# A change to a kernel

A Trainium2 kernel in Tile. Each change is traced through the code before it is run; then its result is given, and at the end why.

## The inputs

From the reference program:

~~~python
D_MODEL = 1024
BATCH = 1
SEQ = 512
DEPTH = 1
PLE_DIM = 256
D_POOL = 512
POOL_WINDOWS = (2, 4, 8, 16)
N_POOL_GROUPS = len(POOL_WINDOWS)
POOL_GROUP = D_POOL // N_POOL_GROUPS
D_ATTN = D_MODEL - D_POOL
N_HEADS = 8
HEAD_DIM = D_ATTN // N_HEADS
MOBA_BLOCK = 256
MOBA_TOPK = 3
Q_CHUNK = 32
NUM_BUCKETS = 32
MAX_DISTANCE = 128
D_FF = 2816
CONV_WIDTH = 3
EPS = 1e-6
D_IN = D_POOL + 3 * D_ATTN
kernel_name = "hybrid_pool_moba_convffn_block"
_drawn_inputs = setup_inputs
def setup_inputs(seed: int = 0) -> dict:
    key = jax.random.key(seed)
    ks = jax.random.split(key, 20)
    f32 = jnp.float32
    nrm = lambda k, shape, s: jax.random.normal(k, shape, f32) * s
    gain = lambda k: 1.0 + nrm(k, (DEPTH, D_MODEL), 0.05)
    return {
        "x": nrm(ks[0], (BATCH, SEQ, D_MODEL), 1.0),
        "p": nrm(ks[1], (DEPTH, BATCH, SEQ, PLE_DIM), 1.0),
        "rel_bias": nrm(ks[2], (NUM_BUCKETS, N_HEADS), 0.5),
        "g_mix_pre": gain(ks[3]),
        "g_mix_post": gain(ks[4]),
        "g_ffn_pre": gain(ks[5]),
        "g_ffn_post": gain(ks[6]),
        "w_in": nrm(ks[7], (DEPTH, D_MODEL, D_IN), D_MODEL ** -0.5),
        "w_pool": nrm(ks[8], (DEPTH, N_POOL_GROUPS, POOL_GROUP, POOL_GROUP), POOL_GROUP ** -0.5),
        "pool_scale": 1.0 + nrm(ks[9], (DEPTH, D_POOL), 0.1),
        "w_out": nrm(ks[10], (DEPTH, D_MODEL, D_MODEL), D_MODEL ** -0.5),
        "w_up": nrm(ks[11], (DEPTH, D_MODEL, 2 * D_FF), D_MODEL ** -0.5),
        "conv_w": nrm(ks[12], (DEPTH, CONV_WIDTH, D_FF), CONV_WIDTH ** -0.5),
        "conv_b": nrm(ks[13], (DEPTH, D_FF), 0.02),
        "w_down": nrm(ks[14], (DEPTH, D_FF, D_MODEL), D_FF ** -0.5),
        "w_ple": nrm(ks[15], (DEPTH, PLE_DIM, D_MODEL), PLE_DIM ** -0.5),
        "w_ple_gate": nrm(ks[16], (DEPTH, D_MODEL, D_MODEL), D_MODEL ** -0.5),
    }
def setup_inputs(seed=0):
    import zlib
    import numpy as np
    out = dict(_drawn_inputs(seed))
    spreads = {}
    factors = {'conv_b': 5.198}
    for name, (base, spread) in spreads.items():
        noise = np.random.default_rng([zlib.crc32(name.encode()), seed]).standard_normal(out[name].shape)
        drawn = base * np.exp(spread * noise) if base else spread * noise
        out[name] = __import__('jax').numpy.asarray(drawn.astype(out[name].dtype))
    for name, factor in factors.items():
        out[name] = (out[name] * factor).astype(out[name].dtype)
    return out
~~~

## The kernel

This version passes the check below.

~~~python
import math
from contextlib import ExitStack
import numpy as np
import concourse.bass as bass
import concourse.tile as tile
from concourse import mybir
from concourse._compat import with_exitstack
from concourse.masks import make_identity
F32 = mybir.dt.float32
F32R = mybir.dt.float32r
AF = mybir.ActivationFunctionType
ALU = mybir.AluOpType
PSUM = bass.MemoryType.PSUM
DRAM = bass.MemoryType.DRAM
P = 128
S = 512
D = 1024
NT = S // P
KD = D // P
PLE = 256
H = 8
DH = 64
FF = 2816
NF = FF // P
EPS = 1e-6
VW = 640
MASKED = 3.0e38
GELU_C = math.sqrt(2.0 / math.pi)
GELU_A = 0.044715
class _Weights:
    RAW, PAIRS = 2, 6
    def __init__(self, nc, pool):
        self.nc, self.pool = nc, pool
        self.chunks, self.raw, self.pairs = [], {}, {}
        self.loaded = self.split = self.used = 0
    def cols(self, w, col):
        self.chunks.append((w[:, col:col + 256].rearrange("(k p) c -> p k c", p=P), 2))
    def rows(self, w, k0, n, col, width):
        src = w[k0 * P:(k0 + n) * P, col:col + width]
        self.chunks.append((src.rearrange("(k p) c -> p k c", p=P), 1))
    def load(self, between=None):
        c = self.loaded
        src, _ = self.chunks[c]
        raw = self.pool.tile([P, 2048], F32, tag="raw", name=f"raw{c}", bufs=self.RAW)
        self.raw[c] = raw.rearrange("p (a b) -> p a b", a=src.shape[1])
        n = 2 if c < 2 else 1
        step = src.shape[1] // n
        for i in range(n):
            part = slice(i * step, (i + 1) * step)
            self.nc.sync.dma_start(self.raw[c][:, part, :], src[:, part, :])
            if between is not None:
                between(i)
        self.loaded += 1
    def ahead(self, n):
        while self.split < min(self.used + n, 2 * len(self.chunks)):
            c, s = divmod(self.split, 2)
            while self.loaded <= c:
                self.load()
            raw, axis = self.raw[c], self.chunks[c][1]
            half = raw.shape[axis] // 2
            part = slice(s * half, (s + 1) * half)
            view = raw[:, part, :] if axis == 1 else raw[:, :, part]
            pair = []
            for kind in "hl":
                t = self.pool.tile([P, 1024], F32R, tag="w" + kind, name=f"w{kind}{self.split}", bufs=self.PAIRS)
                pair.append(t.rearrange("p (a b) -> p a b", a=view.shape[1]))
            self.nc.scalar.copy(pair[0], view)
            self.nc.vector.tensor_sub(pair[1], view, pair[0].bitcast(F32))
            self.pairs[self.split] = pair
            self.split += 1
            if s == 1:
                del self.raw[c]
                while self.loaded < min(c + 1 + self.RAW, len(self.chunks)):
                    self.load()
    def take(self):
        self.ahead(1)
        self.used += 1
        return self.pairs.pop(self.used - 1)
@with_exitstack
def hybrid_layer(ctx, tc, x, p, rel_bias, g_mix_pre, g_mix_post, g_ffn_pre, g_ffn_post, w_in, w_pool,
                 pool_scale, w_out, w_up, conv_w, conv_b, w_down, w_ple, w_ple_gate, onehot, out):
    nc = tc.nc
    act, dve, pool, pe, sp = nc.scalar, nc.vector, nc.gpsimd, nc.tensor, nc.sync
    const = ctx.enter_context(tc.tile_pool(name="const", bufs=1))
    small = ctx.enter_context(tc.tile_pool(name="small", bufs=6))
    keep = ctx.enter_context(tc.tile_pool(name="keep", bufs=1))
    wts = ctx.enter_context(tc.tile_pool(name="wts", bufs=1))
    psum = ctx.enter_context(tc.tile_pool(name="psum", bufs=1, space=PSUM))
    dram = ctx.enter_context(tc.tile_pool(name="dram", bufs=1, space=DRAM))
    banks = {"mm": 2, "s": 3, "pt": 3}
    def bank(name, tag="mm"):
        return psum.tile([P, 512], F32, tag=tag, name=name, bufs=banks[tag])
    W = _Weights(nc, wts)
    for k0 in (0, 4):
        W.rows(w_in, k0, 4, 1536, 512)
    W.cols(w_in, 512)
    W.cols(w_in, 1024)
    W.cols(w_in, 0)
    W.cols(w_in, 768)
    W.cols(w_in, 1280)
    W.cols(w_in, 256)
    for n in range(2):
        for k0 in (0, 4):
            W.rows(w_out, k0, 4, 512 * n, 512)
    for fb in range(NF // 2):
        W.cols(w_up, 256 * fb)
        W.cols(w_up, FF + 256 * fb)
        if fb == 0:
            W.rows(w_ple, 0, 2, 0, D)
    for _ in range(2):
        for fb in range(NF // 2):
            W.rows(w_down, 2 * fb, 2, 0, D)
    for n in range(2):
        for k0 in (0, 4):
            W.rows(w_ple_gate, k0, 4, 512 * n, 512)
    def mm3(o, st, mv, first, last):
        pe.matmul(o, st[1], mv[0], start=first, stop=False)
        pe.matmul(o, st[0], mv[1], start=False, stop=False)
        pe.matmul(o, st[0], mv[0], start=False, stop=last)
    def split(pair, src):
        act.copy(pair[0], src)
        dve.tensor_sub(pair[1], src, pair[0].bitcast(F32))
    ident = const.tile([P, P], F32, name="ident")
    make_identity(nc, ident)
    cols = const.tile([P, 4 * NF + 4], F32, name="cols")
    cw = cols[:, :4 * NF].rearrange("p (w f) -> p w f", w=4)
    pscale = cols[:, 4 * NF:]
    mhalf = const.tile([P, 1], F32, name="mhalf")
    pool.memset(mhalf, -0.5)
    def gains(pl, g, name):
        t = pl.tile([P, D], F32, name=name)
        pool.dma_start(t, bass.AP(tensor=g.tensor, offset=g.offset, ap=[[0, P], [1, D]]))
        return t
    def mean_square(src, junk, name):
        ms = small.tile([P, 1], F32, tag="ms", name=name)
        act.activation(junk, src, AF.Square, scale=D ** -0.5, accum_out=ms)
        return ms
    def rstd_of(ms, name, add=EPS):
        r = small.tile([P, 1], F32, tag="rstd", name=name)
        pool.tensor_scalar(r, ms, add, None, op0=ALU.add)
        pool.tensor_tensor(out=r, in0=r, in1=mhalf, op=ALU.pow)
        return r
    hT = [keep.tile([P, NT, KD, P], F32R, name=f"hT{i}") for i in range(2)]
    def put_transposed(t, src, tag):
        for c in range(2):
            ps = bank(f"tr{t}_{c}", tag)
            for k in range(4):
                pe.transpose(ps[:, k * P:(k + 1) * P], src[:, (4 * c + k) * P:(4 * c + k + 1) * P], ident)
            split([q[:, t, 4 * c:4 * c + 4] for q in hT], ps.rearrange("p (k q) -> p k q", k=4))
    def h_moving(k, half=None):
        part = slice(0, NT) if half is None else slice(2 * half, 2 * half + 2)
        return [q[:, part, k, :] for q in hT]
    def h_stationary(t, k):
        return [q[:, t, k, :] for q in hT]
    def token_product(o, t, subs, ks, first, last, st):
        for k in ks:
            mm3(o, st(t, k), [q[:, k % 2, :] for q in subs[k // 2]], first and k == ks[0], last and k == ks[-1])
    ph1 = ExitStack()
    yt_pool = ph1.enter_context(tc.tile_pool(name="yt", bufs=1, side="right"))
    yT = [yt_pool.tile([P, KD, S], F32R, name=f"yT{i}") for i in range(2)]
    at = ExitStack()
    ap_ = at.enter_context(tc.tile_pool(name="attn", bufs=1, reuse_waits="tile"))
    V = ap_.tile([P, NT, H // 2, 2, 2, DH], F32R, name="V")
    early_ctx = ExitStack()
    early = early_ctx.enter_context(tc.tile_pool(name="early", bufs=1))
    ones = early.tile([1, P], F32, name="ones")
    pool.memset(ones, 1.0)
    g_row = early.tile([1, D], F32, name="g_row")
    xs = [early.tile([P, D], F32, name=f"xa{t}") for t in range(NT)]
    def load_x(t):
        sp.dma_start(xs[t], x[t * P:(t + 1) * P, :])
    sp.dma_start(g_row, bass.AP(tensor=g_mix_pre.tensor, offset=g_mix_pre.offset, ap=[[0, 1], [1, D]]))
    load_x(0)
    W.load(lambda i: load_x(1) if i == 1 else None)
    W.load(lambda i: load_x(2) if i == 1 else None)
    load_x(3)
    oh = early.tile([32, VW], F32, name="oh")
    pool.dma_start(oh, onehot)
    rb = early.tile([32, H], F32, name="rb")
    pool.dma_start(rb, rel_bias)
    W.load()
    rows = early.tile([4 * NF + 4, P], F32, name="rows")
    sp.dma_start(rows[:3 * NF], conv_w.rearrange("w (f p) -> (w f) p", p=P))
    sp.dma_start(rows[3 * NF:4 * NF], conv_b.rearrange("(f p) -> f p", p=P))
    sp.dma_start(rows[4 * NF:], pool_scale.rearrange("(g p) -> g p", p=P))
    idle = bank("idle", "mm")
    def busy(n):
        for _ in range(n):
            pe.transpose(idle[:, :P], ident, ident)
    busy(8)
    g_ps = [bank(f"g_pre{c}", "s") for c in range(2)]
    for c in range(2):
        pe.matmul(g_ps[c], ones, g_row[:, c * 512:(c + 1) * 512], start=True, stop=True)
    busy(5)
    hn = {}
    def first_norm(t):
        hn[t] = early.tile([P, D], F32, tag="hn", name=f"hn{t}", bufs=2)
        r = rstd_of(mean_square(xs[t], hn[t], f"msx{t}"), f"rx{t}")
        for c in range(2):
            part = slice(c * 512, (c + 1) * 512)
            dve.scalar_tensor_tensor(hn[t][:, part], xs[t][:, part], r, g_ps[c], op0=ALU.mult, op1=ALU.mult)
    vps = {}
    def keep_values(t):
        v = vps[t].rearrange("p (g e d) -> p g e d", e=2, d=DH)
        for e in range(2):
            split((V[:, t, :, e, e, :], V[:, t, :, e, 1 - e, :]), v[:, :, e, :])
    def value_part(t, ks, first, last):
        if first:
            vps[t] = bank(f"v{t}")
        token_product(vps[t], t, vsub, ks, first, last, h_stationary)
    vsub = []
    first_norm(0)
    W.ahead(1)
    put_transposed(0, hn[0], "pt")
    vb = early.tile([H, VW], F32, name="vb")
    vb_ps = [bank("vb0", "s"), bank("vb1", "pt")]
    for c in range(2):
        pe.matmul(vb_ps[c][:H, :VW // 2], rb, oh[:, c * VW // 2:(c + 1) * VW // 2], start=True, stop=True)
    W.ahead(2)
    first_norm(1)
    vsub += [W.take() for _ in range(2)]
    value_part(0, range(4), True, False)
    vsub += [W.take() for _ in range(2)]
    first_norm(2)
    put_transposed(1, hn[1], "pt")
    for c in range(2):
        act.mul(vb[:, c * VW // 2:(c + 1) * VW // 2], vb_ps[c][:H, :VW // 2], -1.0)
    pool.memset(vb[:, S:], MASKED)
    value_part(0, range(4, KD), False, True)
    first_norm(3)
    put_transposed(2, hn[2], "pt")
    keep_values(0)
    value_part(1, range(KD), True, True)
    scr = dram.tile([H, P, VW], F32, name="scr")
    sp.dma_start(scr, vb[:, None, :].to_broadcast([H, P, VW]))
    T = {}
    def load_bias(hp):
        T[hp] = ap_.tile([P, 2, S], F32, tag="T", name=f"T{hp}", bufs=2)
        sp.dma_start(T[hp], bass.AP(tensor=scr.tensor, offset=scr.offset + 2 * hp * P * VW + 127,
                                    ap=[[VW - 1, P], [P * VW, 2], [1, S]]))
    load_bias(0)
    load_bias(1)
    put_transposed(3, hn[3], "pt")
    ps = bank("rows", "pt")
    pe.transpose(ps[:, :4 * NF + 4], rows, ident[:4 * NF + 4, :4 * NF + 4])
    act.copy(cols, ps[:, :4 * NF + 4])
    W.ahead(2)
    keep_values(1)
    value_part(2, range(KD), True, True)
    keep_values(2)
    value_part(3, range(KD), True, True)
    keep_values(3)
    early_ctx.close()
    ap2 = at.enter_context(tc.tile_pool(name="attn2", bufs=1, reuse_waits="tile"))
    wpool = ap2.tile([P, S], F32, tag="t", name="wpool", bufs=1).rearrange("p (g d) -> p g d", g=4)
    sp.dma_start(wpool, w_pool.rearrange("g c d -> c g d"))
    wp = [ap2.tile([P, 4, P], F32R, name=f"wp{i}") for i in range(2)]
    inv_count = ap2.tile([P, 16], F32, name="inv_count")
    pool.iota(inv_count, pattern=[[1, 16]], base=1, channel_multiplier=0, allow_small_or_imprecise_dtypes=True)
    dve.reciprocal(inv_count, inv_count)
    ub = [ap2.tile([P, 16 + S], F32, name=f"u{i}") for i in range(3)]
    for u in ub:
        pool.memset(u[:, :16], 0.0)
    def project(name, tag="mm", n=3):
        w = W.take()
        ps = bank(name, tag)
        for k in range(KD):
            mm3(ps, [q[:, k, :] for q in w], h_moving(k), k == 0, k == KD - 1)
        W.ahead(n)
        return ps
    Q, KH, KL, L = {}, {}, {}, {}
    halves = (slice(0, DH), slice(DH, P))
    def query(hp):
        ps = project(f"q{hp}")
        for e in range(2):
            h, own = 2 * hp + e, halves[e]
            Q[h] = ap2.tile([P, S], F32R, tag=f"Q{e}", name=f"Q{h}", bufs=2)
            act.mul(Q[h][own, :], ps[own, :], -(DH ** -0.5))
            dve.scalar_tensor_tensor(Q[h][halves[1 - e], :], ps[own, :], -(DH ** -0.5), Q[h][own, :].bitcast(F32),
                                     op0=ALU.mult, op1=ALU.subtract)
    def key(hp):
        ps = project(f"k{hp}")
        KL[hp] = ap2.tile([P, S], F32R, tag="KL", name=f"KL{hp}", bufs=2)
        for e in range(2):
            h, own = 2 * hp + e, halves[e]
            KH[h] = ap2.tile([P, S], F32R, tag=f"KH{e}", name=f"KH{h}", bufs=2)
            act.copy(KH[h][own, :], ps[own, :])
            act.copy(KH[h][halves[1 - e], :], ps[own, :])
            dve.tensor_sub(KL[hp][own, :], ps[own, :], KH[h][own, :].bitcast(F32))
    place = {3: (0, 0, 768), 2: (1, 0, 384), 1: (2, 0, 128), 0: (2, 256, 0)}
    def scores(h):
        hp, e = divmod(h, 2)
        own = halves[e]
        bk = [bank(f"s{h}_{b}", "s") for b in range(3)]
        for i, (b, c, _) in place.items():
            q, n = slice(i * P, (i + 1) * P), max(i + 1, 2) * P
            pe.matmul(bk[b][:, c:c + n], Q[h][:, q], KH[h][:, :n], start=True, stop=False)
            pe.matmul(bk[b][:, c:c + n], Q[h][own, q], KL[hp][own, :n], start=False, stop=True)
        L[h] = ap2.tile([P, 1280], F32, tag="L", name=f"L{h}", bufs=1)
        m = small.tile([P, 12], F32, tag="m", name=f"m{h}", bufs=2)
        for i, (b, c, o) in place.items():
            n = (i + 1) * P
            l = L[h][:, o:o + n]
            dve.tensor_tensor_reduce(out=l, in0=bk[b][:, c:c + n], in1=T[hp][:, e, S - n:], scale=1.0, scalar=MASKED,
                                     op0=ALU.add, op1=ALU.min, accum_out=m[:, i:i + 1])
            act.activation(l, l, AF.Exp, bias=m[:, i:i + 1], scale=-1.0, accum_out=m[:, 4 + i:5 + i])
        if e and hp < 2:
            load_bias(hp + 2)
        dve.reciprocal(m[:, 8:], m[:, 4:8])
        for i, (b, c, o) in place.items():
            l = L[h][:, o:o + (i + 1) * P]
            dve.tensor_scalar_mul(l, l, m[:, 8 + i:9 + i])
    PT = [ap2.tile([P, 1408], F32R, name=f"PT{i}") for i in range(2)]
    pool.memset(ub[0], 0.0)
    for q in PT:
        act.copy(q[:, :P], ub[0][:, :P])
    groups = (((0, 0), (0, 1), (0, 2), (0, 3)), ((1, 1), (1, 2), (1, 3)), ((2, 2), (2, 3), (3, 3)))
    def transposes(h):
        at_ = P
        for b, blocks in enumerate(groups):
            ps = bank(f"pt{h}_{b}", "pt")
            for c, (j, i) in enumerate(blocks):
                o = place[i][2] + j * P
                pe.transpose(ps[:, c * P:(c + 1) * P], L[h][:, o:o + P], ident)
            n = len(blocks) * P
            split([q[:, at_:at_ + n] for q in PT], ps[:, :n])
            at_ += n
    def moving(q, j):
        if j < 3:
            o = (P, P + 512, P + 896)[j]
            return q[:, o:o + (NT - j) * P]
        return q.rearrange("p (a b) -> p a b", b=P)[:, 0::10, :]
    def values(h):
        hp, e = divmod(h, 2)
        ps = bank(f"o{h}")
        for j in range(NT):
            o = ps[:, min(j, 2) * P:]
            if j == 3:
                o = o.rearrange("p (a b) -> p a b", b=P)
            w = V[:, j, hp, e].rearrange("p a d -> p (a d)")
            for c in (1, 0):
                pe.matmul(o, w, moving(PT[c], j), start=j == 0 and c == 1, stop=j == NT - 1 and c == 0)
        rows = slice(e * DH, (e + 1) * DH)
        other = slice((1 - e) * DH, (2 - e) * DH)
        hi, lo = (q[rows, 4 + hp, :] for q in yT)
        t = ap2.tile([P, S], F32, tag="t", name=f"t{h}", bufs=1)
        act.copy(t[rows, :], ps[other, :])
        act.copy(hi, ps[rows, :])
        dve.tensor_sub(ps[rows, :], ps[rows, :], hi.bitcast(F32))
        dve.tensor_add(lo, ps[rows, :], t[rows, :])
    pooled = {}
    def pool_in(g):
        w = 2 << g
        ps = project(f"u{g}", n=4 if g == 3 else 3)
        act.copy(ub[0][:, 16:], ps)
        src = ub[0]
        for lvl in range(g + 1):
            nxt = ub[1 + lvl % 2]
            pool.tensor_tensor(out=nxt[:, 16:], in0=src[:, 16:], in1=src[:, 16 - (1 << lvl):16 + S - (1 << lvl)],
                               op=ALU.add)
            src = nxt
        pool.tensor_tensor(out=src[:, 16:16 + w], in0=src[:, 16:16 + w], in1=inv_count[:, :w], op=ALU.mult)
        pool.tensor_scalar(src[:, 16 + w:], src[:, 16 + w:], 1.0 / w, None, op0=ALU.mult)
        pooled[g] = ap2.tile([P, S], F32, tag="pd", name=f"pd{g}", bufs=1)
        pool.tensor_tensor(out=pooled[g], in0=src[:, 16:], in1=ub[0][:, 16:], op=ALU.subtract)
    def pool_mid(g):
        src = pooled[g]
        pooled[g] = [ap2.tile([P, S], F32R, tag=f"p{i}", name=f"p{i}_{g}", bufs=1) for i in range(2)]
        split(pooled[g], src)
    def pool_out(g, tag="mm"):
        mp = bank(f"mix{g}", tag)
        mm3(mp, [q[:, g, :] for q in wp], pooled[g], True, True)
        act.mul(yT[0][:, g, :], mp, pscale[:, g:g + 1])
        dve.scalar_tensor_tensor(yT[1][:, g, :], mp, pscale[:, g:g + 1], yT[0][:, g, :].bitcast(F32),
                                 op0=ALU.mult, op1=ALU.subtract)
    def y_stationary(t, k):
        return [q[:, k, t * P:(t + 1) * P] for q in yT]
    yb = {}
    part = (4, 5, 0, 1, 6)
    query(0)
    query(1)
    key(0)
    key(1)
    split(wp, wpool)
    scores(0)
    fills = {0: [lambda: pool_in(0)], 1: [lambda: pool_in(1)],
             2: [lambda: query(2), lambda: pool_out(0)],
             3: [lambda: query(3), lambda: key(2), lambda: pool_out(1)],
             4: [lambda: key(3)], 5: [lambda: pool_in(2)],
             6: [lambda: pool_in(3)]}
    after = {0: lambda: pool_mid(0), 1: lambda: pool_mid(1), 5: lambda: pool_mid(2)}
    wo = []
    def out_part(t, n, ks, first, last):
        if not wo:
            wo.extend(W.take() for _ in range(4))
        if first:
            yb[t, n] = bank(f"y{t}_{n}", "mm" if t == 0 else "s")
        token_product(yb[t, n], t, wo, ks, first, last, y_stationary)
    fills[7] = [lambda: out_part(0, 0, part, True, False)]
    for h in range(H):
        for f in fills[h]:
            f()
        if h:
            values(h - 1)
            if h - 1 in after:
                after[h - 1]()
        transposes(h)
        if h < H - 1:
            scores(h + 1)
    out_part(1, 0, part, True, False)
    pool_out(2, "pt")
    values(H - 1)
    pool_mid(3)
    out_part(2, 0, part, True, False)
    pool_out(3, "pt")
    out_part(3, 0, part, True, False)
    at.close()
    res = ctx.enter_context(tc.tile_pool(name="res", bufs=1, reuse_waits="tile"))
    X = [res.tile([P, D], F32, name=f"x{t}") for t in range(NT)]
    E = res.tile([P, NT, D], F32, name="ple")
    op_ = ph1.enter_context(tc.tile_pool(name="outp", bufs=1, side="right", reuse_waits="tile"))
    g_post = gains(op_, g_mix_post, "g_mix_post")
    g_pre = gains(op_, g_ffn_pre, "g_ffn_pre")
    for t in range(NT):
        pool.dma_start(X[t], x[t * P:(t + 1) * P, :])
    pT = [res.tile([P, 2, S], F32R, name=f"pT{i}") for i in range(2)]
    pin = op_.tile([P, NT, PLE], F32, name="pin")
    pool.dma_start(pin, p.rearrange("(t q) c -> q t c", q=P))
    ya = [op_.tile([P, D], F32, tag="ya", name=f"ya{t}", bufs=4) for t in range(NT)]
    s0 = []
    for t in range(NT):
        out_part(t, 0, (2, 3, 7), False, True)
        if t == NT - 1:
            wo = [W.take() for _ in range(4)]
            W.ahead(1)
        junk = op_.tile([P, D], F32, tag="hn", name=f"junk{t}", bufs=2)
        ms = mean_square(yb[t, 0], junk[:, :512], f"msy{t}_0")
        s = op_.tile([P, 1], F32, tag="s0", name=f"s0_{t}", bufs=NT)
        pool.tensor_scalar(s, ms, EPS, None, op0=ALU.add)
        s0.append(s)
        dve.tensor_mul(ya[t][:, :512], yb[t, 0], g_post[:, :512])
        if t < NT - 1:
            W.ahead(2)
    def second_norm(t, n=0):
        hn = op_.tile([P, D], F32, tag="hn", name=f"h2n{t}", bufs=2)
        ms = mean_square(yb[t, 1], hn[:, :512], f"msy{t}_1")
        dve.tensor_mul(ya[t][:, 512:], yb[t, 1], g_post[:, 512:])
        r = rstd_of(ms, f"ry{t}", s0[t])
        dve.scalar_tensor_tensor(X[t], ya[t], r, X[t], op0=ALU.mult, op1=ALU.add)
        if t:
            put_transposed(t - 1, h2[t - 1], "pt")
        ms = mean_square(X[t], hn, f"msh{t}")
        dve.tensor_mul(ya[t], X[t], g_pre)
        r = rstd_of(ms, f"rh{t}")
        W.ahead(n)
        dve.tensor_scalar_mul(hn, ya[t], r)
        h2.append(hn)
    h2 = []
    low, high = range(4), range(4, KD)
    first = []
    def up_half(i, half):
        w, ps = first[i]
        for k in range(KD):
            mm3(ps[:, half * 256:(half + 1) * 256], [q[:, k, :] for q in w], h_moving(k, half), k == 0, k == KD - 1)
    def up_part(i):
        first.append((W.take(), bank(f"up{i}", "mm" if i < 2 else "s")))
        up_half(i, 0)
    out_part(0, 1, range(KD), True, True)
    for k in range(2):
        ps = bank(f"trp{k}", "pt")
        for t in range(NT):
            pe.transpose(ps[:, t * P:(t + 1) * P], pin[:, t, k * P:(k + 1) * P], ident)
        split([q[:, k, :] for q in pT], ps)
    W.ahead(2)
    second_norm(0)
    out_part(1, 1, range(KD), True, True)
    out_part(2, 1, low, True, False)
    second_norm(1)
    out_part(2, 1, high, False, True)
    out_part(3, 1, low, True, False)
    second_norm(2)
    out_part(3, 1, high, False, True)
    W.ahead(3)
    up_part(0)
    second_norm(3, 3)
    up_part(1)
    up_part(2)
    put_transposed(3, h2[3], "pt")
    W.ahead(2)
    up_part(3)
    c_ = {}
    def gate_post(f, pg):
        c0 = cp.tile([P, S], F32, tag="c0", name=f"c0_{f}", bufs=3)
        act.activation(c0, pg, AF.Identity, bias=cw[:, 3, f:f + 1], scale=cw[:, 2, f:f + 1])
        dve.scalar_tensor_tensor(c0[:, 1:], pg[:, :S - 1], cw[:, 1, f:f + 1], c0[:, 1:], op0=ALU.mult, op1=ALU.add)
        dve.scalar_tensor_tensor(c0[:, 2:], pg[:, :S - 2], cw[:, 0, f:f + 1], c0[:, 2:], op0=ALU.mult, op1=ALU.add)
        c_[f] = c0
        return lambda: gelu(f)
    def gelu(f):
        c0 = c_[f]
        sq = cp.tile([P, S], F32, tag="sq", name=f"sq_{f}")
        act.square(sq, c0)
        dve.tensor_scalar(sq, sq, GELU_A * GELU_C, GELU_C, op0=ALU.mult, op1=ALU.add)
        dve.tensor_mul(sq, sq, c0)
        act.activation(sq, sq, AF.Tanh)
        dve.scalar_tensor_tensor(c0, sq, 1.0, c0, op0=ALU.add, op1=ALU.mult)
    def value_post(f, pv):
        dve.scalar_tensor_tensor(M[:, f, :], c_.pop(f), 0.5, pv, op0=ALU.mult, op1=ALU.mult)
    ph1.close()
    late = ExitStack()
    lp = late.enter_context(tc.tile_pool(name="late", bufs=1, reuse_waits="tile"))
    M = lp.tile([P, NF, S], F32, name="M")
    dn_ctx = ExitStack()
    dp = dn_ctx.enter_context(tc.tile_pool(name="down", bufs=2, side="right", reuse_waits="tile"))
    g_post = gains(dp, g_ffn_post, "g_ffn_post")
    m_ = {}
    def m_split(i):
        if i < 2 * NF and i not in m_:
            pair, f = divmod(i, NF)
            m_[i] = [dp.tile([P, 2 * P], F32R, tag=f"m{c}", name=f"m{c}_{i}", bufs=3) for c in "hl"]
            split(m_[i], M[:, f, 2 * pair * P:2 * (pair + 1) * P])
    cp_ctx = ExitStack()
    cp = cp_ctx.enter_context(tc.tile_pool(name="conv", bufs=2, side="right", reuse_waits="tile"))
    rest = lambda: None
    for i, (post, f) in enumerate(((gate_post, 0), (gate_post, 1), (value_post, 0), (value_post, 1))):
        up_half(i, 1)
        W.ahead(min(3 + i, 5))
        more = post(f, first[i][1])
        rest()
        rest = more or (lambda: None)
    we = [W.take() for _ in range(2)]
    def embedding(t, n):
        ps = bank(f"e{t}_{n}", "pt")
        for k in range(2):
            mm3(ps, [q[:, k, t * P:(t + 1) * P] for q in pT], [q[:, 0, n * 512:(n + 1) * 512] for q in we[k]],
                k == 0, k == 1)
        act.copy(E[:, t, n * 512:(n + 1) * 512], ps)
    tags = ("mm", "s", "mm", "s", "s")
    u = 0
    for fb in range(1, NF // 2):
        for post in (gate_post, value_post):
            for f in (2 * fb, 2 * fb + 1):
                ps = project(f"{post.__name__[:4]}{f}", tags[u % 5])
                rest()
                rest = post(f, ps) or (lambda: None)
                if f == NF - 1 and post is gate_post:
                    for c in range(3):
                        m_split(c)
                if u < 4:
                    embedding(u, 0)
                    embedding(u, 1)
                u += 1
    cp_ctx.close()
    zp = dn_ctx.enter_context(tc.tile_pool(name="down2", bufs=2, side="right", reuse_waits="tile"))
    def third_norm(t, acc):
        z = zp.tile([P, D], F32, tag="z", name=f"z{t}")
        ms = [mean_square(acc[n], z[:, n * 512:(n + 1) * 512], f"msd{t}_{n}") for n in range(2)]
        yield
        s = small.tile([P, 1], F32, tag="s1", name=f"s1_{t}")
        pool.tensor_scalar(s, ms[0], EPS, None, op0=ALU.add)
        r = rstd_of(ms[1], f"rd{t}", s)
        for n in range(2):
            dve.tensor_mul(z[:, n * 512:(n + 1) * 512], acc[n], g_post[:, n * 512:(n + 1) * 512])
            yield
        dve.scalar_tensor_tensor(X[t], z, r, X[t], op0=ALU.mult, op1=ALU.add)
        yield
        put_transposed(t, X[t], "mm" if t == 0 else "s")
        yield
    def steps(gens):
        for g in gens:
            yield from g
    todo = iter(())
    for pair in range(2):
        t0 = 2 * pair
        tg = ("mm", "mm", "s", "s") if pair == 0 else ("s", "pt", "pt", "pt")
        acc = [[bank(f"d{t0 + a}_{n}", tg[2 * a + n]) for n in range(2)] for a in range(2)]
        for f in range(NF):
            i = pair * NF + f
            for c in range(3):
                m_split(i + c)
            w = W.take()
            m = m_.pop(i)
            m_[i] = None
            for a in range(2):
                for n in range(2):
                    mm3(acc[a][n], [q[:, a * P:(a + 1) * P] for q in m], [q[:, 0, n * 512:(n + 1) * 512] for q in w],
                        f == 0, f == NF - 1)
            W.ahead(4)
            next(todo, None)
        todo = steps([third_norm(t0 + a, acc[a]) for a in range(2)])
    late.close()
    gp = dn_ctx.enter_context(tc.tile_pool(name="gatep", bufs=3, side="right", reuse_waits="tile"))
    def gate_out(t, c0, width, ps):
        cols = slice(c0, c0 + width)
        sg = gp.tile([P, width], F32, tag="sg", name=f"sg{t}_{c0}")
        act.activation(sg, ps, AF.Sigmoid)
        dve.tensor_mul(sg, sg, E[:, t, cols])
        dve.tensor_add(sg, sg, X[t][:, cols])
        sp.dma_start(out[t * P:(t + 1) * P, cols], sg)
    for _ in range(4):
        next(todo)
    wq = [W.take() for _ in range(4)]
    for n in range(2):
        for t in range(NT):
            if n and t == NT - 1:
                for c in range(0, 512, 256):
                    ps = bank(f"g{t}_{n}_{c}")
                    sub = [[q[:, :, c:c + 256] for q in w] for w in wq]
                    token_product(ps[:, c:c + 256], t, sub, range(KD), True, True, h_stationary)
                    gate_out(t, n * 512 + c, 256, ps[:, c:c + 256])
                continue
            ps = bank(f"g{t}_{n}")
            token_product(ps, t, wq, range(KD), True, True, h_stationary)
            if n == 0 and t < 2:
                next(todo)
                if t == 0:
                    for _ in range(4):
                        next(todo)
            if n == 0 and t == NT - 1:
                wq = [W.take() for _ in range(4)]
            elif n == 0 and t:
                W.ahead(2)
            gate_out(t, n * 512, 512, ps)
    dn_ctx.close()
def _bias_onehot():
    n = np.arange(S - 1, -1, -1)
    nf = np.maximum(n, 1).astype(np.float32)
    large = 16 + (np.log(nf / np.float32(16)) / np.float32(math.log(8.0)) * np.float32(16)).astype(np.int32)
    bucket = np.where(n < 16, n, np.minimum(large, 31))
    oh = np.zeros((32, VW), np.float32)
    oh[bucket, np.arange(S)] = 1.0
    return oh
_INS = ["x", "p", "rel_bias", "g_mix_pre", "g_mix_post", "g_ffn_pre", "g_ffn_post", "w_in", "w_pool",
        "pool_scale", "w_out", "w_up", "conv_w", "conv_b", "w_down", "w_ple", "w_ple_gate"]
_LEAD = {"x": 1, "p": 2, "rel_bias": 0}
def kernel(**inputs):
    import concourse.bacc as bacc
    from concourse.bass_utils import run_bass_kernel_spmd
    nc = bacc.Bacc("TRN2", target_bir_lowering=False, num_devices=1)
    arrays, args = {}, []
    def add(name, a):
        arrays[f"in_{name}"] = a
        args.append(nc.dram_tensor(f"in_{name}", a.shape, mybir.dt.from_np(a.dtype), kind="ExternalInput").ap())
    for name in _INS:
        a = np.ascontiguousarray(inputs[name])
        add(name, a.reshape(a.shape[_LEAD.get(name, 1):]))
    add("onehot", _bias_onehot())
    out = nc.dram_tensor("out", (S, D), F32, kind="ExternalOutput").ap()
    with tile.TileContext(nc) as tc:
        with tc.manual_schedule():
            hybrid_layer(tc, *args, out)
    r = run_bass_kernel_spmd(nc, [arrays], core_ids=[0])
    return r.results[0]["out"].reshape(1, S, D)
~~~

## The check

Each version is built for the chip and then run in the instruction-level simulator with its race detector on. The run must end, and the outputs must be finite and agree with the reference within bounds. A version can fail by a data race, a semaphore race, a deadlock, NaN or inf, wrong values, a read of memory that it has not written, or a refusal by the build. The simulator fills memory that was never written with NaN and refuses most reads of bytes that still belong to an earlier tile. Tile gives a tile its slot at its first write; tiles of one tag take their slots in the order in which the code first writes them, while other ready work may be reordered; a deadlock over slots is found when the kernel is built.

## Change 1, to the kernel above

~~~diff
--- before.py
+++ after.py
@@ -33,6 +33,7 @@
         self.nc, self.pool = nc, pool
         self.chunks, self.raw, self.pairs = [], {}, {}
         self.loaded = self.split = self.used = 0
+        self.pending = []
     def cols(self, w, col):
         self.chunks.append((w[:, col:col + 256].rearrange("(k p) c -> p k c", p=P), 2))
     def rows(self, w, k0, n, col, width):
@@ -51,9 +52,11 @@
             if between is not None:
                 between(i)
         self.loaded += 1
-    def ahead(self, n):
+    def ahead_hi(self, n):
         while self.split < min(self.used + n, 2 * len(self.chunks)):
             c, s = divmod(self.split, 2)
+            if self.loaded <= c:
+                self.ahead_lo()
             while self.loaded <= c:
                 self.load()
             raw, axis = self.raw[c], self.chunks[c][1]
@@ -65,13 +68,20 @@
                 t = self.pool.tile([P, 1024], F32R, tag="w" + kind, name=f"w{kind}{self.split}", bufs=self.PAIRS)
                 pair.append(t.rearrange("p (a b) -> p a b", a=view.shape[1]))
             self.nc.scalar.copy(pair[0], view)
+            self.pairs[self.split] = pair
+            self.pending.append((c, s, view, pair))
+            self.split += 1
+    def ahead_lo(self):
+        for c, s, view, pair in self.pending:
             self.nc.vector.tensor_sub(pair[1], view, pair[0].bitcast(F32))
-            self.pairs[self.split] = pair
-            self.split += 1
             if s == 1:
                 del self.raw[c]
                 while self.loaded < min(c + 1 + self.RAW, len(self.chunks)):
                     self.load()
+        self.pending = []
+    def ahead(self, n):
+        self.ahead_hi(n)
+        self.ahead_lo()
     def take(self):
         self.ahead(1)
         self.used += 1
@@ -203,7 +213,9 @@
     def keep_values(t):
         v = vps[t].rearrange("p (g e d) -> p g e d", e=2, d=DH)
         for e in range(2):
-            split((V[:, t, :, e, e, :], V[:, t, :, e, 1 - e, :]), v[:, :, e, :])
+            act.copy(V[:, t, :, e, e, :], v[:, :, e, :])
+        for e in range(2):
+            dve.tensor_sub(V[:, t, :, e, 1 - e, :], v[:, :, e, :], V[:, t, :, e, e, :].bitcast(F32))
     def value_part(t, ks, first, last):
         if first:
             vps[t] = bank(f"v{t}")
@@ -261,12 +273,17 @@
     ub = [ap2.tile([P, 16 + S], F32, name=f"u{i}") for i in range(3)]
     for u in ub:
         pool.memset(u[:, :16], 0.0)
-    def project(name, tag="mm", n=3):
+    norms = []
+    def finish_norm():
+        while norms:
+            norms.pop()()
+    def project(name, tag="mm", n=2):
         w = W.take()
         ps = bank(name, tag)
         for k in range(KD):
             mm3(ps, [q[:, k, :] for q in w], h_moving(k), k == 0, k == KD - 1)
         W.ahead(n)
+        finish_norm()
         return ps
     Q, KH, KL, L = {}, {}, {}, {}
     halves = (slice(0, DH), slice(DH, P))
@@ -276,6 +293,8 @@
             h, own = 2 * hp + e, halves[e]
             Q[h] = ap2.tile([P, S], F32R, tag=f"Q{e}", name=f"Q{h}", bufs=2)
             act.mul(Q[h][own, :], ps[own, :], -(DH ** -0.5))
+        for e in range(2):
+            h, own = 2 * hp + e, halves[e]
             dve.scalar_tensor_tensor(Q[h][halves[1 - e], :], ps[own, :], -(DH ** -0.5), Q[h][own, :].bitcast(F32),
                                      op0=ALU.mult, op1=ALU.subtract)
     def key(hp):
@@ -286,9 +305,11 @@
             KH[h] = ap2.tile([P, S], F32R, tag=f"KH{e}", name=f"KH{h}", bufs=2)
             act.copy(KH[h][own, :], ps[own, :])
             act.copy(KH[h][halves[1 - e], :], ps[own, :])
+        for e in range(2):
+            h, own = 2 * hp + e, halves[e]
             dve.tensor_sub(KL[hp][own, :], ps[own, :], KH[h][own, :].bitcast(F32))
     place = {3: (0, 0, 768), 2: (1, 0, 384), 1: (2, 0, 128), 0: (2, 256, 0)}
-    def scores(h):
+    def scores(h, n=0):
         hp, e = divmod(h, 2)
         own = halves[e]
         bk = [bank(f"s{h}_{b}", "s") for b in range(3)]
@@ -297,6 +318,7 @@
             pe.matmul(bk[b][:, c:c + n], Q[h][:, q], KH[h][:, :n], start=True, stop=False)
             pe.matmul(bk[b][:, c:c + n], Q[h][own, q], KL[hp][own, :n], start=False, stop=True)
         L[h] = ap2.tile([P, 1280], F32, tag="L", name=f"L{h}", bufs=1)
+        W.ahead_hi(n)
         m = small.tile([P, 12], F32, tag="m", name=f"m{h}", bufs=2)
         for i, (b, c, o) in place.items():
             n = (i + 1) * P
@@ -306,10 +328,13 @@
             act.activation(l, l, AF.Exp, bias=m[:, i:i + 1], scale=-1.0, accum_out=m[:, 4 + i:5 + i])
         if e and hp < 2:
             load_bias(hp + 2)
-        dve.reciprocal(m[:, 8:], m[:, 4:8])
-        for i, (b, c, o) in place.items():
-            l = L[h][:, o:o + (i + 1) * P]
-            dve.tensor_scalar_mul(l, l, m[:, 8 + i:9 + i])
+        W.ahead_lo()
+        def norm():
+            dve.reciprocal(m[:, 8:], m[:, 4:8])
+            for i, (b, c, o) in place.items():
+                l = L[h][:, o:o + (i + 1) * P]
+                dve.tensor_scalar_mul(l, l, m[:, 8 + i:9 + i])
+        norms.append(norm)
     PT = [ap2.tile([P, 1408], F32R, name=f"PT{i}") for i in range(2)]
     pool.memset(ub[0], 0.0)
     for q in PT:
@@ -351,7 +376,7 @@
     pooled = {}
     def pool_in(g):
         w = 2 << g
-        ps = project(f"u{g}", n=4 if g == 3 else 3)
+        ps = project(f"u{g}", n=4 if g == 3 else 2)
         act.copy(ub[0][:, 16:], ps)
         src = ub[0]
         for lvl in range(g + 1):
@@ -396,7 +421,7 @@
         if first:
             yb[t, n] = bank(f"y{t}_{n}", "mm" if t == 0 else "s")
         token_product(yb[t, n], t, wo, ks, first, last, y_stationary)
-    fills[7] = [lambda: out_part(0, 0, part, True, False)]
+    fills[7] = [lambda: out_part(0, 0, part, True, False), finish_norm]
     for h in range(H):
         for f in fills[h]:
             f()
@@ -406,7 +431,7 @@
                 after[h - 1]()
         transposes(h)
         if h < H - 1:
-            scores(h + 1)
+            scores(h + 1, 3)
     out_part(1, 0, part, True, False)
     pool_out(2, "pt")
     values(H - 1)
@@ -540,7 +565,7 @@
     for fb in range(1, NF // 2):
         for post in (gate_post, value_post):
             for f in (2 * fb, 2 * fb + 1):
-                ps = project(f"{post.__name__[:4]}{f}", tags[u % 5])
+                ps = project(f"{post.__name__[:4]}{f}", tags[u % 5], 3)
                 rest()
                 rest = post(f, ps) or (lambda: None)
                 if f == NF - 1 and post is gate_post:
@@ -564,7 +589,7 @@
             yield
         dve.scalar_tensor_tensor(X[t], z, r, X[t], op0=ALU.mult, op1=ALU.add)
         yield
-        put_transposed(t, X[t], "mm" if t == 0 else "s")
+        put_transposed(t, X[t], "mm" if t < 2 else "s")
         yield
     def steps(gens):
         for g in gens:
~~~

### Trace

1. The diff, hunk by hunk.
 - `_Weights.__init__`: adds `pending`, a Python list.
 - `ahead` becomes `ahead_hi` (tiles of tags "wh" and "wl", the ScalarE copy) and `ahead_lo` (the VectorE subtract, release of `raw`, further loads). Tags "raw" (2 slots), "wh" and "wl" (6 each).
 - `keep_values`: two copies, then two subtracts, on `V` and the "mm" bank.
 - `project`: adds `norms` and `finish_norm`; default n goes from 3 to 2.
 - `query`, `key`: the same instructions grouped by engine.
 - `scores(h, n=0)`: adds `W.ahead_hi(n)`, `W.ahead_lo()`, and defers the softmax normalisation into `norms`.
 - `pool_in`: n of 2 or 4. `fills[7]` gains `finish_norm`. The loop calls `scores(h + 1, 3)`. The FFN `project` calls pass 3.
 - `third_norm`: transposes of t=1 move from tag "s" to "mm".

2. `ahead_hi` and `ahead_lo` as a pair. Does anything read a low half before it is written? `take` calls `ahead(1)`, and `ahead` always ends in `ahead_lo`, so a plain `ahead` leaves nothing pending. Inside `ahead_hi`, `if self.loaded <= c: self.ahead_lo()` flushes the pending subtracts before more chunks are needed. With chunks 0 to 2 loaded at first, the split of half 1 puts `(0, 1, ...)` in `pending`; its flush deletes `raw[0]` and loads up to `c + 1 + 2`, as before. A view held in `pending` refers to a raw tile whose next occupant is loaded only after the subtract is emitted. The raw side closes.

3. `keep_values`, `query`, `key`. Do the regrouped subtracts still follow their high halves? In `keep_values` `V[:, t, :, e, e, :]` is copied for both e before either subtract; destinations `[e, 1 - e]` are disjoint from `[e, e]`. In `query` both `Q[h][own, :]` are written by `act.mul` before the VectorE reads, and h and own are recomputed in the second loop. `key` does the same with `KH`. Every operand is unchanged, so these close.

4. `norms`. Is every `norm` run before `transposes(h)` reads `L[h]`? `scores(0)` appends one; `fills[0]` calls `pool_in(0)`, whose `project` runs `finish_norm`. h=1 has `pool_in(1)`, h=2 `query(2)`, h=3 `query(3)`, h=4 `key(3)`, h=5 and 6 `pool_in`, h=7 the explicit `finish_norm`. `m`, `h` and `place` are captured per call, and "m" has two slots with one pending norm at a time. Closed.

5. The argument of `W.ahead_hi(n)` in `scores`. The signature is `def scores(h, n=0)`. What value does n hold when the call is reached? Between them stands
 `for i, (b, c, _) in place.items():`
 ` q, n = slice(i * P, (i + 1) * P), max(i + 1, 2) * P`.
 This assigns the same local name. `place` iterates i = 3, 2, 1, 0, giving n = 512, 384, 256, 256. After the loop n is 256, whatever was passed. So `scores(0)` calls `W.ahead_hi(256)`, not `W.ahead_hi(0)`.

6. What `ahead_hi(256)` does. The chunk count: w_in 2 + 6, w_out 4, w_up 22 with w_ple 1, w_down 22, w_ple_gate 4, in all 61 chunks and 122 halves. The bound is `min(self.used + n, 2 * len(self.chunks))`. At `scores(0)`, used is 4 (values) + 2 (`query`) + 2 (`key`) = 8, so the bound is min(264, 122) = 122. The split count is 10, since `key(1)` ended with `W.ahead(2)`. The loop therefore emits the split of halves 10 to 121 at this one place: 112 ScalarE copies, with the subtracts and loads flushed along the way, all ahead of the first `Exp` of `scores(0)`.

7. Can six slots carry that? Halves 8 and 9 are live, and halves 10 to 13 can take the slots of 4 to 7, whose matmuls were emitted in `query` and `key`. Tag "wh" then holds 8 to 13. Half 14 needs the slot of half 8, and half 15 needs the slot of half 9.
 Chunk 4 is `W.cols(w_in, 0)`, so half 8 is u0 and half 9 is u1. The matmuls that read them are in `pool_in(0)` and `pool_in(1)`, both emitted later than the writes of 14 and 15.

8. Could the engines still untangle it, as separate queues? Take the lenient case, in which half 14 waits only for the u0 matmuls on TensorE. Those need `hT`, half 8 and an "mm" bank. The two "mm" banks belonged to k0 and k1, already evacuated by earlier copies, so u0 can run and half 14 may get its slot.
 Half 15 waits for the u1 matmuls. They stand on TensorE behind `transposes(0)`, since the loop at h=0 emits `pool_in(0)`, then `transposes(0)`, then `scores(1)`, and only at h=1 `pool_in(1)`.
 `transposes(0)` reads `L[0]`, written by `act.activation(l, l, AF.Exp, ...)` and scaled in `norm`. That `Exp` stands on ScalarE behind the copy of half 15. The Trainium skill's TensorE page states that matmuls start and complete in program order and that ScalarE is strict FIFO. A transpose is a matmul in transpose mode, so it cannot be passed.

9. The cycle: the copy into wh15 waits for the u1 matmuls to release wh9; these wait for `transposes(0)`; they wait for `Exp` of `scores(0)`; that waits in the ScalarE queue for the copy into wh15. Does a reordering open it? The kernel runs under `tc.manual_schedule()`. Even with free movement of the `Exp`, `PSUM` and "L" dependencies would have to let much later code run first: half 121 needs half 115 consumed, and half 115 belongs to the final gate weights. In the emitted order nothing can advance. The "wl" tag has the same six slots and the same readers, so it forms the same cycle through VectorE.

10. The remaining places. The later calls `scores(h + 1, 3)` lose their 3 to the same assignment, but split is already 122 by then. The FFN `project(..., 3)` keeps its earlier depth. In `third_norm`, t=1 taking "mm" uses two tiles per token from two slots, each evacuated by `split`. No new buffer is added, so no space sum grows. All new operands keep their engines and memories.

11. Weighing. The split of the weight work, the regrouped subtracts and the deferred norms close at the quoted lines. The overwritten `n` does not: it makes the first call of `scores` request all 122 halves from six slots whose readers come later. This is met on every schedule that keeps the written order, before any number is computed from it. The forecast is a deadlock over the "wh"/"wl" slots, most likely found when the kernel is built.

Verdict before the run: it deadlocks (chance of passing: 3 in 100).

### Result

The version deadlocked.

~~~text
DeadlockException: Deadlock detected!
Tile wh15_600 (needed by I-602, InstTensorCopy from kernel.py::70) is waiting for a slot of tag 'wh' of pool 'wts' (bufs=6); all of that tag's slots are held by wh10_577, wh11_580, wh12_583, wh13_586, wh14_597, wh9_548.
Tile raw9_611 (needed by I-612, InstDMACopy from kernel.py::51) is waiting for a slot of tag 'raw' of pool 'wts' (bufs=2); all of that tag's slots are held by raw7_591, raw8_595.
If the tiles on a line above must be live at the same time, raise bufs= for their tag or give some of them another tag.
  line 674, in kernel: with tile.TileContext(nc) as tc:
~~~

## Trying a fix

Steps 5 to 9 found it: the loop's `n` reaches `W.ahead_hi(n)` as 256. The stuck `wh15_600` is step 9's copy, with `wh9_548` among the six holders; `raw9_611` follows, since `raw7_591` still awaits the split of half 15. The parameter needs its own name.

~~~diff
--- before.py
+++ after.py
@@ -310,5 +310,5 @@
             dve.tensor_sub(KL[hp][own, :], ps[own, :], KH[h][own, :].bitcast(F32))
     place = {3: (0, 0, 768), 2: (1, 0, 384), 1: (2, 0, 128), 0: (2, 256, 0)}
-    def scores(h, n=0):
+    def scores(h, lead=0):
         hp, e = divmod(h, 2)
         own = halves[e]
@@ -319,5 +319,5 @@
             pe.matmul(bk[b][:, c:c + n], Q[h][own, q], KL[hp][own, :n], start=False, stop=True)
         L[h] = ap2.tile([P, 1280], F32, tag="L", name=f"L{h}", bufs=1)
-        W.ahead_hi(n)
+        W.ahead_hi(lead)
         m = small.tile([P, 12], F32, tag="m", name=f"m{h}", bufs=2)
         for i, (b, c, o) in place.items():
~~~

No line in `scores` assigns `lead`, so `scores(0)` splits nothing and later calls reach at most `used + 3`. Such a half reuses the slot of a half at most `used - 4`, whose matmuls are already emitted. `split` then reaches 20 by `pool_in(3)`, and the final four takes of `w_out` fit six slots. The deferred norms and the moved transposes, hidden until now, carry a small remaining risk. Chance of passing: 90 in 100.

The patched version passed the check.

The pass confirms the name clash as the fault and finds no second one behind it; no hunk was tested alone, and the patched version was not run on a chip. The patch cures the fault and gives up nothing of the change. `second_norm(t, n=0)` has no such clash. A `split` of 20 covers the takes at `fills[7]`, the first four of the eight of `w_out`. The last four fit as well: halves 20 and 21 reuse the slots of 14 and 15, and halves 22 and 23 those of 18 and 16, whose last matmuls are written before them.

## Why change 1 failed

The deciding rule is that a slot is freed only after the last reader of its tile: a request may run ahead only as far as some slot of the tag can come free without waiting for the request itself. Half 14 meets this although the u0 matmuls are written later, since they stand before `transposes(0)` on TensorE; half 15 does not. Before the change `scores` requested no weights, and every request in the attention phase passed `W.ahead` a count of at most 4 that no loop reassigned.

On a chip. The build stops while the instructions are being ordered, so no program exists and nothing reaches a chip.

The trace in hindsight. The forecast was right, by the right cause. Step 5 decided it by finding the overwritten `n`, and steps 6 to 9 carried it to the cycle; their counts recount correctly. The patched version changes that name alone and passes.

Step 2 is false where it says the next raw occupant "is loaded only after the subtract is emitted". The third `W.load()`, chunk 2, stands before `W.ahead(1)`, so its load is written before the subtracts of raw0, whose slot it needs; the passing kernel has the same order.

In step 6, "all ahead of the first `Exp`" holds for the copies and the loads but not for every subtract. The last flush inside `ahead_hi` comes at chunk 59, so the subtracts of halves 118 to 121 stay pending until the `W.ahead_lo()` written after the `Exp` loop. The cycle does not depend on them.

The result settles step 8's lenient case: wh8 was released and wh14 got a slot. Step 9's remark on free reordering was not run.

To carry over. When a change adds a parameter to an existing function, check whether any line, a loop's included, assigns the same name before the parameter is used, and follow the resulting value to where it is used, here the prefetch bound against the tag's slots.
